# A change to a kernel

A Trainium2 kernel in raw Bass for eight cores. Each change is traced through the code before it is run; then its result is given, and at the end why.

## The inputs

From the reference program:

~~~python
D_MODEL = 1024
BATCH = 8
SEQ = 4096
DEPTH = 2
DEC_BATCH = 8
DEC_SEQ = 64
PAST_LEN = 1024
Q_BLOCK = 128
FOX_HEADS = 8
FOX_HEAD_DIM = 64
FOX_DIM = FOX_HEADS * FOX_HEAD_DIM
CONV_DIM = 512
CONV_WIDTH = 3
GMLP_CHUNK = 128
GMLP_GROUPS = 8
GMLP_DIM = D_MODEL
GMLP_GROUP_DIM = GMLP_DIM // GMLP_GROUPS
MEM_LEN = 256
MEM_HEADS = 4
MEM_HEAD_DIM = 128
MEM_DIM = MEM_HEADS * MEM_HEAD_DIM
D_FF = ((8 * D_MODEL + 3 * 256 - 1) // (3 * 256)) * 256
N_EVEN = (DEPTH + 1) // 2
N_ODD = DEPTH // 2
DEEPNORM_ALPHA = (2 * DEPTH) ** 0.25
DEEPNORM_BETA = (8 * DEPTH) ** -0.25
LN_EPS = 1e-5
EVEN_SPLITS = (FOX_DIM, 2 * FOX_DIM, 3 * FOX_DIM, 3 * FOX_DIM + FOX_HEADS,
               3 * FOX_DIM + FOX_HEADS + CONV_DIM, 3 * FOX_DIM + FOX_HEADS + 2 * CONV_DIM)
EVEN_IN_DIM = 3 * FOX_DIM + FOX_HEADS + 3 * CONV_DIM
def setup_inputs(seed: int = 0) -> dict:
    key = jax.random.key(seed)
    ks = iter(jax.random.split(key, 40))
    nrm = lambda shape, s=1.0: jax.random.normal(next(ks), shape, jnp.float32) * s
    d = D_MODEL
    return {
        'x_prompt': nrm((BATCH, SEQ, d)),
        'x_sample': nrm((DEC_BATCH, DEC_SEQ, d)),
        'cache_fox_k': nrm((N_EVEN, DEC_BATCH, PAST_LEN, FOX_HEADS, FOX_HEAD_DIM)),
        'cache_fox_v': nrm((N_EVEN, DEC_BATCH, PAST_LEN, FOX_HEADS, FOX_HEAD_DIM)),
        'cache_fox_logf': jax.nn.log_sigmoid(nrm((N_EVEN, DEC_BATCH, PAST_LEN, FOX_HEADS)) + 2.5),
        'state_conv': nrm((N_EVEN, DEC_BATCH, CONV_WIDTH - 1, CONV_DIM), 0.5),
        'cache_mem_k': nrm((DEPTH, DEC_BATCH, MEM_LEN, MEM_HEADS, MEM_HEAD_DIM)),
        'cache_mem_v': nrm((DEPTH, DEC_BATCH, MEM_LEN, MEM_HEADS, MEM_HEAD_DIM)),
        'mem_prompt': nrm((BATCH, MEM_LEN, d)),
        'w_in_even': nrm((N_EVEN, d, EVEN_IN_DIM), d ** -0.5),
        'b_forget': jax.random.uniform(next(ks), (N_EVEN, FOX_HEADS), jnp.float32, 1.0, 4.0),
        'conv_w': nrm((N_EVEN, CONV_WIDTH, CONV_DIM), CONV_WIDTH ** -0.5),
        'w_out_even': nrm((N_EVEN, FOX_DIM + CONV_DIM, d), (FOX_DIM + CONV_DIM) ** -0.5 * DEEPNORM_BETA),
        'w_in_odd': nrm((N_ODD, d, 2 * GMLP_DIM), d ** -0.5),
        'b_in_odd': nrm((N_ODD, 2 * GMLP_DIM), 0.02),
        'gmlp_norm_g': 1.0 + nrm((N_ODD, GMLP_DIM), 0.02),
        'gmlp_norm_b': nrm((N_ODD, GMLP_DIM), 0.02),
        'gmlp_w_s': nrm((N_ODD, GMLP_GROUPS, GMLP_CHUNK, GMLP_CHUNK), GMLP_CHUNK ** -0.5),
        'gmlp_b_s': 1.0 + nrm((N_ODD, GMLP_GROUPS, GMLP_CHUNK), 0.02),
        'w_out_odd': nrm((N_ODD, GMLP_DIM, d), GMLP_DIM ** -0.5 * DEEPNORM_BETA),
        'mem_w_q': nrm((DEPTH, d, MEM_DIM), d ** -0.5),
        'mem_w_k': nrm((DEPTH, d, MEM_DIM), d ** -0.5),
        'mem_w_v': nrm((DEPTH, d, MEM_DIM), d ** -0.5),
        'mem_w_o': nrm((DEPTH, MEM_DIM, d), MEM_DIM ** -0.5 * DEEPNORM_BETA),
        'ffn_w_gate': nrm((DEPTH, d, D_FF), d ** -0.5),
        'ffn_w_up': nrm((DEPTH, d, D_FF), d ** -0.5),
        'ffn_w_down': nrm((DEPTH, D_FF, d), D_FF ** -0.5 * DEEPNORM_BETA),
        'ln_g': 1.0 + nrm((DEPTH, 3, d), 0.02),
        'ln_b': nrm((DEPTH, 3, d), 0.02),
    }
~~~

## The kernel

This version passes the check below. Parts that the changes do not touch are left out, as marked.

~~~python
import contextlib
from dataclasses import dataclass
import numpy as np
import concourse.bass as bass
import concourse.mybir as mybir
from concourse.bass_utils import run_bass_kernel_spmd
F32 = mybir.dt.float32
BF16 = mybir.dt.bfloat16
AF = mybir.ActivationFunctionType
ALU = mybir.AluOpType
NTILE = 8
SMP = 8
ALPHA = float((2 * 2) ** 0.25)
EPS = 1e-5
MSC = float(128 ** -0.5)
TOK = 4160
WSPEC = {
    'win0': (1024, 3080), 'wout0': (1024, 1024), 'win1': (1024, 2048), 'wout1': (1024, 1024),
}
for _l in range(2):
    WSPEC[f'mq{_l}'] = (1024, 512); WSPEC[f'mk{_l}'] = (1024, 512); WSPEC[f'mv{_l}'] = (1024, 512)
    WSPEC[f'mo{_l}'] = (512, 1024)
    WSPEC[f'fg{_l}'] = (1024, 2816); WSPEC[f'fu{_l}'] = (1024, 2816); WSPEC[f'fd{_l}'] = (2816, 1024)
BIG = 210944
class Counts:
    def __init__(self, known):
        self.known = known
        self.at = {}
        self.n = {}
        self.bank = {}
    def mark(self, sem, key, by):
        self.n[sem] = self.n.get(sem, 0) + by
        self.at[sem, key] = self.n[sem]
        return by
class Lane:
    def __init__(self, e, name, sems, counts):
        self.e = e
        self.name = name
        self.sems = sems
        self.counts = counts
        self.seen = {}
    def wait_ge(self, sem, key):
        if not self.counts.known:
            return
        v = self.counts.known[sem, key]
        if v > self.seen.get(sem, 0):
            self.seen[sem] = v
            self.e.wait_ge(self.sems[sem], v)
    def done(self, key):
        return self.sems[self.name], self.counts.mark(self.name, key, 1)
    def landed(self, sem, key):
        return self.sems[sem], self.counts.mark(sem, key, 16)
# ... lines 53 to 62 left out
ORDER = [0, SMP, 1, 2, 3, 4, 5, 6, 7]
GORDER = [0, 1, 2, 3, 4, 5, 6, 7, SMP]
TAG = {t: GORDER.index(t) for t in GORDER}
def cols_of(t):
    return (4096, 64) if t == SMP else (t * 512, 512)
FFN_TILES = [(i * 384, 384) for i in range(10)] + [(3840, 320)]
XSEQ = [(t, s) for t in ORDER for s in range(1 if t == SMP else 4)]
XIDX = {k: i for i, k in enumerate(XSEQ)}
XSLOT = {k: i % 2 for i, k in enumerate(XSEQ)}
STGSEQ = [(p, t, s) for t in ORDER for p in ('kt', 'vt') for s in range(1 if t == SMP else 4)]
STGIDX = {k: i for i, k in enumerate(STGSEQ)}
PIECES = [(4096, 64, SMP)] + [(t * 512 + j * 256, 256, t) for t in range(NTILE) for j in range(2)]
# ... lines 75 to 98 left out
        for k, (stage, at) in enumerate(piece_stages(u)):
            places.setdefault(max(18 if u < 3 else 0, int(begin[u] + at * turn)), []).append((begin[u] + at * turn, u, k, stage))
    for u, (_, _, t) in enumerate(PIECES[1:15], 1):
        at = max(begin[u] - 0.5 * turn, 8 * (t + 1) * (t + 2) + 4)
# ... lines 103 to 125 left out
STEPS, ATT, ATT_TAIL = attention_order()
# ... lines 127 to 129 left out
    def norm_of(i):
        at = {3: [('st', i)], 4: [('sub', i, 0)], 5: [('rs', i), ('sub', i, 1)], 6: [('mul', i, 0)], 7: [('mul', i, 1)]}
        for c in range(8):
            at.setdefault(7 + c, []).append(('aff', i, c))
        if l == 0:
            at[15] = [('sp', i)]
        else:
            for s in range(3):
                at[16 + 2 * s] = [('y', i, s)]
        return at
    for i in range(n):
        out.append(('ld', i))
        at = norm_of(i - 1) if i > 0 else {}
# ... lines 143 to 150 left out
def gmlp_order():
    out = []
    last = len(GORDER)
# ... lines 154 to 210 left out
    return out + [('free', 2)], end + [('aff', q, 1, c) for c in range(8)] + [('sp', q)]
def spread(main, fill, first):
    out = list(main[:first])
    rest = main[first:]
    done = 0
    for k, x in enumerate(rest):
        out.append(x)
        upto = (k + 1) * len(fill) // len(rest)
        for stages in fill[done:upto]:
            out += stages if isinstance(stages, list) else [stages]
        done = upto
    return out
# ... lines 223 to 229 left out
    two = lambda stages: [stages[j:j + 2] for j in range(0, len(stages), 2)]
# ... lines 231 to 236 left out
    at = first.index(('g', ('v', 0, 3)))
# ... lines 238 to 247 left out
PLAN = whole_order()
def build_once(known):
    nc = bass.Bass("TRN2", target_bir_lowering=False)
    din = lambda name, shape: nc.dram_tensor(name, list(shape), F32, kind="ExternalInput").ap()
    dout = lambda name, shape: nc.dram_tensor(name, list(shape), F32, kind="ExternalOutput").ap()
# ... lines 253 to 267 left out
    hid = lambda name, shape, dt: nc.dram_tensor(name, list(shape), dt, kind="Internal").ap()
    XD = [hid(f'x_{k}', (128, 8, TOK), F32) for k in range(4)]
    QD = hid('q_d', (128, 4, 4096), BF16); CVD = hid('cv_d', (128, 4, 4096), BF16); ATD = hid('at_d', (128, 4, 4096), BF16)
    MKD = hid('mk_d', (128, 4, 256), BF16); MVD = hid('mv_d', (128, 2, 512), BF16)
    counts = Counts(known)
    es = contextlib.ExitStack()
    with es:
        sb = lambda name, shape, dt: es.enter_context(nc.sbuf_tensor(name, list(shape), dt))
        ident = sb('ident', (128, 128), F32); ident_b = sb('ident_b', (128, 128), BF16)
        colsA = sb('colsA', (128, 96), F32); colsB = sb('colsB', (128, 44), F32)
        inv_b = sb('inv_b', (128, 128), BF16); ones_b = sb('ones_b', (128, 128), BF16)
        big = sb('big', (128, BIG // 2), BF16)
        PS = [es.enter_context(nc.psum_tensor(f'ps{i}', [128, 512], F32)) for i in range(8)]
        def view(off, shape, dt):
            n = int(np.prod(shape))
            a = big[:, off // 2: off // 2 + n] if dt == BF16 else big[:, off // 2: off // 2 + 2 * n].bitcast(F32)
            if len(shape) == 2:
                return a.rearrange("p (a b) -> p a b", a=shape[0])
            if len(shape) == 3:
                return a.rearrange("p (a b c) -> p a b c", a=shape[0], b=shape[1])
            return a
        KT = view(0, (4, 4096), BF16)
# ... lines 290 to 297 left out
        ca = [view(164352 + i * 2048, (512,), F32) for i in range(2)]
        QTst = view(168448, (4, 512), BF16); CVst = view(172544, (4, 512), BF16)
        kcs = view(176640, (8, 512), BF16)
        stg = [view(184832 + i * 2048, (512,), F32) for i in range(4)]
        sS = [view(193024 + i * 2304, (9, 64), F32) for i in range(2)]
        sP = [view(197632 + i * 1152, (9, 64), BF16) for i in range(2)]
        sR = view(199936, (64,), F32)
        tri = view(201216, (128,), F32); onesf = view(201728, (128,), F32)
        lf = view(202240, (32, 8), F32)
        biasb = [view(201216 + i * 1024, (32, 8), F32) for i in range(2)]
        ctok = view(203264, (32, 8), F32); carry = view(204288, (33, 8), F32)
        mask_b = view(205376, (128,), BF16); eight = view(205632, (128,), BF16)
        bfb = view(205888, (8,), F32); lft = view(205952, (4, 8), F32)
        ctok_s = view(206080, (9, 8), F32); carry_s = view(206400, (10, 8), F32); lf_s = view(206720, (9, 8), F32)
        bias_s = view(207040, (9, 8), F32)
        hist = view(207360, (4, 2), F32); hist_s = view(207424, (4, 2), F32)
        T2f = view(207488, (3, 8), F32)
        FR = [view(209152 + i * 64, (4, 4), F32) for i in range(2)]
        catS = view(207616, (8, 64), BF16); QS = view(208640, (4, 64), BF16)
        wout0 = view(65792, (8, 1024), BF16); mq0 = view(82176, (8, 512), BF16); mo0 = view(90368, (4, 1024), BF16)
        mkv = [view(98560 + i * 8192, (8, 512), BF16) for i in range(2)]
        norm1 = Norm((None, view(184704, (2, 256), F32)), view(186752, (512,), F32), view(188800, (512,), F32),
                     view(190848, (512,), BF16), view(191872, (512,), BF16), view(119808, (256,), F32), view(120832, (256,), F32),
                     view(121856, (256,), F32))
        catL = [view(98560 + i * 4096, (8, 256), BF16) for i in range(2)]
# ... lines 323 to 326 left out
        catA = [view(147456 + i * 4096, (4, 512), BF16) for i in range(2)]
        Pb = [view(156032 + i * 2048, (2, 512), BF16) for i in range(4)]
        aug = view(164224, (4, 384), BF16)
        QT = view(167296, (4, 512), BF16)
        QM = view(171392, (4, 256), BF16); OM = view(173440, (4, 256), BF16)
        PM = [view(175488 + i * 1024, (2, 256), BF16) for i in range(2)]
# ... lines 333 to 338 left out
        HT = view(139264, (22, 384), BF16)
# ... lines 340 to 354 left out
        UT = view(108544, (8, 512), BF16); VN = view(116736, (4, 1024), BF16); GT = view(124928, (8, 512), BF16)
# ... lines 356 to 378 left out
        wide = lambda a, k, n: a[:, 0:n].unsqueeze(1).to_broadcast([128, k, n])
        asb = lambda p: p.bitcast(BF16)
        two = lambda p, n: p[:, 0:2 * n].rearrange("p (a b) -> p a b", a=2)
# ... lines 382 to 393 left out
        sems = {n: es.enter_context(nc.semaphore('s_' + n)) for n in names}
        block = es.enter_context(nc.Block())
        def tensor_program(pe):
# ... lines 397 to 399 left out
            def claim(b, key, *by):
                for who, k in freed.get(b, ()):
                    pe.wait_ge(who, k)
                freed[b] = by
                counts.bank[key] = b
                return PS[b]
            def rotate(banks, key, *by):
                i = turn.get(banks, 0)
                turn[banks] = i + 1
                return claim(banks[i % len(banks)], key, *by)
            def chain(out, ks, lhs, rhs, first, last):
                for kc in ks:
                    i = mm(out, lhsT=lhs(kc), rhs=rhs(kc), start=(kc == first), stop=(kc == last))
                return i
            def moments(ln, n, N, banks):
                pe.wait_ge('pool', ('sum', ln))
                b6 = rotate(banks, ('mean', ln), ('dve', ('mu', ln)))
                b7 = rotate(banks, ('msq', ln), ('dve', ('var', ln)))
                mm(b6[:, 0:n], lhsT=inv_b[:, :], rhs=N.sbf[:, 0:n], start=True, stop=True)
                mm(b7[:, 0:n], lhsT=inv_b[:, :], rhs=N.qbf[:, 0:n], start=True, stop=True).then_inc(*pe.done(('st', ln)))
            ALL = tuple(range(8))
            def xpose(i, subs):
                t = ORDER[i]
                sw = 64 if t == SMP else 128
                for s in subs:
                    slot = XSLOT[t, s]
                    pe.wait_ge(f'xi{slot}', ('x', t, s))
                    for half in range(2):
                        ps = rotate(ALL, ('xin', t, s, half), ('act', ('xin', t, s, half)))
                        for q in range(4):
                            c = half * 4 + q
                            last = tr(out=ps[:, q * 128:q * 128 + sw], in_=xin[slot][0:sw, c * 128:(c + 1) * 128], identity=ident[0:sw, 0:sw])
                        last.then_inc(*pe.done(('xin', t, s, half)))
# ... lines 433 to 441 left out
            for i, t in enumerate(ORDER):
# ... lines 443 to 471 left out
                for cc in range(4):
# ... lines 473 to 477 left out
                    if cc == 0:
                        ps = rotate(ALL, ('cum', t), ('dve', ('cum', t)))
                        pe.wait_ge('dve', ('lf', t))
                        if t == SMP:
# ... lines 482 to 484 left out
                            mm(ps[0:64, 128:136], lhsT=tri[0:64, 0:64], rhs=lf_s[0:64, 8, :], start=True, stop=True)
                            mm(ps[:, 136:144], lhsT=onesf[0:64, :], rhs=lf_s[0:64, 8, :], start=True, stop=True).then_inc(*pe.done(('cum', t)))
                        else:
                            mm(ps[:, 0:32], lhsT=tri[:, :], rhs=lf[:, 4 * t:4 * t + 4, :], start=True, stop=True)
                            mm(ps[:, 32:64], lhsT=onesf[:, :], rhs=lf[:, 4 * t:4 * t + 4, :], start=True, stop=True).then_inc(*pe.done(('cum', t)))
                if t == SMP:
                    pe.wait_ge('c_kst', 0)
# ... lines 492 to 496 left out
                    for h in range(9):
                        if h < 8:
# ... lines 499 to 504 left out
                            for b in range(8):
                                mm(pa[:, b * 64:(b + 1) * 64], lhsT=KT[p0:p0 + 64, c, (23 + b) * 128:(24 + b) * 128], rhs=QS[p0:p0 + 64, c, :], start=True, stop=True)
                            mm(pb[0:64, 0:64], lhsT=KT[p0:p0 + 64, c, 3968:4032], rhs=QS[p0:p0 + 64, c, :], start=True, stop=True).then_inc(*pe.done(('ss', h)))
                        if h > 0:
                            c, e_ = (h - 1) // 2, (h - 1) % 2
                            po = rotate(ALL, ('so', h - 1), ('dve', ('scat', h - 1)))
                            pe.wait_ge('c_vc', 0)
# ... lines 512 to 514 left out
                            for b in range(9):
                                kw = 64 if b == 8 else 128
                                p = sP[(h - 1) % 2][0:kw, b, :]
                                mm(po[64 * e_:64 * e_ + 64, 0:64], lhsT=Vs[0:kw, 23 + b, (h - 1) * 64:h * 64], rhs=p, start=(b == 0), stop=(b == 8))
                            for b in range(9):
                                kw = 64 if b == 8 else 128
                                p = sP[(h - 1) % 2][0:kw, b, :]
                                last = mm(po[64 * e_:64 * e_ + 64, 64:128], lhsT=ones_b[0:kw, 0:64], rhs=p, start=(b == 0), stop=(b == 8))
                            last.then_inc(*pe.done(('so', h - 1)))
            SB = ((0, 1), (2, 3))
            FILL = (6, 7)
            hold = {}
            TAIL = (6, 7, 0, 1, 2, 3)
            def fill_bank(u, part, key, *by):
                return rotate(TAIL, key, *by) if u >= 15 else claim(6 + part, key, *by)
            def attention(it):
                kind = it[0]
                if kind == 'S':
                    g = it[1]
                    t, c, b = STEPS[g]
                    qlo = max(0, b - 4 * t) * 128
                    pair = [claim(SB[g % 2][e_], ('s', g, e_), ('act', ('exp', g, e_))) for e_ in range(2)]
                    pe.wait_ge(f'qt{c}', t)
                    for e_ in range(2):
                        p0 = e_ * 64
                        last = mm(pair[e_][:, qlo:512], lhsT=KT[p0:p0 + 64, c, b * 128:(b + 1) * 128], rhs=QT[p0:p0 + 64, c, qlo:512], start=True, stop=(b < 4 * t or qlo >= 384))
                    if b >= 4 * t and qlo < 384:
                        pe.wait_ge('dve', ('aug', t, c))
                        for e_ in range(2):
                            p0 = e_ * 64
                            last = mm(pair[e_][:, qlo:384], lhsT=eight[p0:p0 + 64, :], rhs=aug[p0:p0 + 64, c, qlo:384], start=False, stop=True)
                    last.then_inc(*pe.done(('s', g)))
                elif kind == 'PV':
                    g = it[1]
                    t, c, b = STEPS[g]
                    d = b - 4 * t
                    qlo = max(0, d) * 128
                    pe.wait_ge(*(('dve', ('mask', g)) if d >= 0 else ('act', ('exp', g, 1))))
                    first, end = b in (0, 4 * t), b in (4 * t - 1, 4 * t + 3)
                    part = 'past' if d < 0 else 'now'
                    if first:
                        claim(4, ('o', t, c), ('dve', ('evac', t, c, part)))
                    for e_ in range(2):
                        mm(PS[4][64 * e_:64 * e_ + 64, qlo:512], lhsT=Vs[:, b, c * 128 + 64 * e_:c * 128 + 64 * e_ + 64], rhs=Pb[g % 4][:, e_, qlo:512], start=first, stop=end)
                    if first:
                        claim(5, ('den', t, c), ('dve', ('rec', t, c, part)))
                    for e_ in range(2):
                        last = mm(PS[5][64 * e_:64 * e_ + 64, qlo:512], lhsT=ones_b[:, 0:64], rhs=Pb[g % 4][:, e_, qlo:512], start=first, stop=end)
                    last.then_inc(*pe.done(('pv', g)))
                elif kind == 'wo':
# ... lines 565 to 600 left out
                elif kind == 'sm':
                    _, u, h = it
                    _, n, t = PIECES[u]
                    K = memKTs0 if t == SMP else memKT0
# ... lines 605 to 610 left out
                elif kind == 'om':
                    _, u, h = it
                    _, n, t = PIECES[u]
                    V = memVs0 if t == SMP else memV0
# ... lines 615 to 715 left out
            def gated(it):
# ... lines 717 to 768 left out
                elif kind == 'sm':
                    h = it[2]
                    K = memKTs1 if t == SMP else memKT1
                    pe.wait_ge('act', ('qm1', t, h))
                    pe.wait_ge(*(('act', ('kms', 1)) if t == SMP else ('mk1', 0)))
                    for mb in range(2):
                        ps = rotate(six, ('sm1', t, h, mb), ('act', ('pm1', t, h, mb)))
                        mm(ps[:, 0:n], lhsT=K[:, h, mb * 128:(mb + 1) * 128], rhs=QMg(t)[:, h, 0:n], start=True, stop=True).then_inc(*pe.done(('sm1', t, h, mb)))
                elif kind == 'om':
                    h = it[2]
                    V = memVs1 if t == SMP else memV1
# ... lines 780 to 805 left out
        def scalar_program(act):
            bank = lambda key: PS[counts.bank[key]]
            run = act.e.activation
            def stage(key, n_rows):
                i = STGIDX[key]
                act.wait_ge('pe', key)
                if key[0] == 'vt':
                    act.wait_ge('dve', key)
                if i >= 4:
                    act.wait_ge(f'so{i % 4}', STGSEQ[i - 4])
                act.e.copy(out=stg[i % 4][0:n_rows, :], in_=bank(key)[0:n_rows, :]).then_inc(*act.done(key))
            def square(ln, m, n, x, N, prior):
                act.wait_ge('dve', ('res', ln, m))
                if m >= 2:
                    act.wait_ge('pool', ('qa', ln, max(1, m - 2)))
                elif prior is not None:
                    act.wait_ge('pool', ('sum', prior))
                run(out=N.sq[m % 2][:, 0:n], in_=x[:, m, 0:n], func=AF.Square).then_inc(*act.done(('sq', ln, m)))
            def deviation(ln, n, N):
                act.wait_ge('dve', ('var', ln))
                run(out=N.rstd[:, 0:n], in_=N.var[:, 0:n], func=AF.Ln, bias=EPS).then_inc(*act.done(('lnv', ln)))
                act.wait_ge('act', ('lnv', ln))
                run(out=N.rstd[:, 0:n], in_=N.rstd[:, 0:n], func=AF.Exp, scale=-0.5).then_inc(*act.done(('rstd', ln)))
            def affine(ln, n, x, l, k, c):
                act.wait_ge('dve', ('nrm', ln, c // 4))
                run(out=x[:, c, 0:n], in_=x[:, c, 0:n], func=AF.Identity, bias=lnb(l, k, c), scale=lng(l, k, c)).then_inc(*act.done(('aff', ln, c)))
            def evict_x(i, subs):
                t = ORDER[i]
                sw = 64 if t == SMP else 128
                for s in subs:
                    for half in range(2):
                        act.wait_ge('pe', ('xin', t, s, half))
                        if i > 0:
                            act.wait_ge('x0s', ORDER[i - 1])
                            act.wait_ge('dve', ('xb', ORDER[i - 1], 0 if ORDER[i - 1] == SMP else 3))
                        act.e.copy(out=xTa[:, half * 4:half * 4 + 4, s * 128:s * 128 + sw],
                                   in_=four(bank(('xin', t, s, half))[:, :])[:, :, 0:sw]).then_inc(*act.done(('xin', t, s, half)))
# ... lines 843 to 848 left out
            for i, t in enumerate(ORDER):
# ... lines 850 to 862 left out
                for c in range(4):
                    act.wait_ge('pe', ('k', t, c))
                    act.e.copy(out=KT[:, c, k0:k0 + n], in_=bank(('k', t, c))[:, 0:n]).then_inc(*act.done(('k', t, c)))
                evict_x(i + 1, nxt[0:2]) if nxt else None
                for p in ('kt', 'vt'):
# ... lines 868 to 902 left out
            def mem_out(key):
                j = outs[0]
                outs[0] += 1
                if j >= 4:
                    act.wait_ge(f'mo{j % 4}', j - 4)
                act.e.copy(out=mst_out[j % 4][:, :], in_=bank(key)[:, :]).then_inc(*act.done(key))
            def attention(it):
# ... lines 910 to 913 left out
                elif kind == 'S':
# ... lines 915 to 921 left out
                    for e_ in range(2):
                        h = 2 * c + e_
                        run(out=Pb[g % 4][:, e_, qlo:512], in_=bank(('s', g, e_))[:, qlo:512], func=AF.Exp, bias=biasb[t % 2][:, b, h:h + 1],
                            scale=0.125).then_inc(*act.done(('exp', g, e_)))
                elif kind == 'rc':
                    _, t, c = it
# ... lines 928 to 960 left out
                elif kind == 'mem':
                    _, part, l = it
                    if part == 'k':
                        K = memKT0 if l == 0 else memX[0]
# ... lines 965 to 1002 left out
            def prepare(k):
                if k == 0:
                    act.wait_ge('pe', ('kms', 1))
                    act.e.copy(out=memKTs1[:, :, :], in_=asb(bank(('kms', 1))[:, :]).rearrange("p (c x) -> p c x", c=4)).then_inc(*act.done(('kms', 1)))
                    return
                for j in range(2):
                    act.wait_ge('pe', ('wsT', j))
                    act.e.copy(out=wsT[:, 4 * j:4 * j + 4, :], in_=four(bank(('wsT', j))[:, :])).then_inc(*act.done(('wsT', j)))
            prior = [None]
            def recip(t, h, n):
                r = Rg(t, h)[:, 0:n]
                act.wait_ge('pe', ('om1', t, h))
                if h >= 2:
                    act.wait_ge('dve', ('om1', t, h - 2))
                run(out=r, in_=bank(('dm1', t, h))[:, 0:n], func=AF.Ln).then_inc(*act.done(('dml', t, h)))
                act.wait_ge('act', ('dml', t, h))
                run(out=r, in_=r, func=AF.Exp, scale=-1.0).then_inc(*act.done(('rcm', t, h)))
# ... lines 1020 to 1086 left out
        def vector_program(dve):
# ... lines 1088 to 1090 left out
            def residual(ln, m, n, x):
                dve.wait_ge('pe', ('proj', ln, m))
                stt(out=x[:, m, 0:n], in0=x[:, m, 0:n], scalar=ALPHA, in1=bank(('proj', ln, m))[:, 0:n],
                    op0=ALU.mult, op1=ALU.add).then_inc(*dve.done(('res', ln, m)))
            def moments(ln, n, N):
                dve.wait_ge('pe', ('st', ln))
                copy(out=N.mu[:, 0:n], in_=bank(('mean', ln))[:, 0:n]).then_inc(*dve.done(('mu', ln)))
                dve.wait_ge('dve', ('mu', ln))
                tt(out=N.var[:, 0:n], in0=N.mu[:, 0:n], in1=N.mu[:, 0:n], op=ALU.mult).then_inc(*dve.done(('mm', ln)))
                dve.wait_ge('dve', ('mm', ln))
                tt(out=N.var[:, 0:n], in0=bank(('msq', ln))[:, 0:n], in1=N.var[:, 0:n], op=ALU.subtract).then_inc(*dve.done(('var', ln)))
            def center(ln, n, x, N, h):
                v = x[:, 4 * h:4 * h + 4, 0:n]
                tt(out=v, in0=v, in1=wide(N.mu, 4, n), op=ALU.subtract).then_inc(*dve.done(('sub', ln, h)))
            def scale_up(ln, n, x, N, h):
                v = x[:, 4 * h:4 * h + 4, 0:n]
                dve.wait_ge('act', ('rstd', ln))
                dve.wait_ge('dve', ('sub', ln, h))
                tt(out=v, in0=v, in1=wide(N.rstd, 4, n), op=ALU.mult).then_inc(*dve.done(('nrm', ln, h)))
            def normalize(ln, n, x, N):
                for h in range(2):
                    v = x[:, 4 * h:4 * h + 4, 0:n]
                    tt(out=v, in0=v, in1=wide(N.mu, 4, n), op=ALU.subtract).then_inc(*dve.done(('sub', ln, h)))
                dve.wait_ge('act', ('rstd', ln))
                for h in range(2):
                    v = x[:, 4 * h:4 * h + 4, 0:n]
                    dve.wait_ge('dve', ('sub', ln, h))
                    tt(out=v, in0=v, in1=wide(N.rstd, 4, n), op=ALU.mult).then_inc(*dve.done(('nrm', ln, h)))
            def cast_x(i, subs):
                t = ORDER[i]
                sw = 64 if t == SMP else 128
                for s in subs:
                    dve.wait_ge('act', ('xin', t, s, 1))
                    copy(out=xba[i % 2][:, :, s * 128:s * 128 + sw], in_=xTa[:, :, s * 128:s * 128 + sw]).then_inc(*dve.done(('xb', t, s)))
            cast_x(0, (0, 1, 2, 3))
            for i, t in enumerate(ORDER):
# ... lines 1127 to 1138 left out
                dve.wait_ge('pe', ('f', t))
                dve.wait_ge('bfb', 0)
                tt(out=lt, in0=bank(('f', t))[0:sw, 0:8 * nsub].rearrange("p (a b) -> p a b", a=nsub), in1=bfb[0:sw, :].unsqueeze(1).to_broadcast([sw, nsub, 8]),
                   op=ALU.add).then_inc(*dve.done(('f', t)))
# ... lines 1143 to 1147 left out
                for cc in range(4):
# ... lines 1149 to 1168 left out
                    if cc == 0:
                        dve.wait_ge('pe', ('cum', t))
                        ps = bank(('cum', t))
                        if t == SMP:
# ... lines 1173 to 1180 left out
                            dve.wait_ge('dve', ('cum', t))
                            tt(out=bias_s[:, 0:8, :], in0=wide(carry_s[:, 9, :], 8, 8), in1=ctok_s[:, 0:8, :], op=ALU.subtract)
                            tt(out=bias_s[0:64, 8, :], in0=carry_s[0:64, 9, :], in1=ctok_s[0:64, 8, :], op=ALU.subtract).then_inc(*dve.done('bias_s'))
                        else:
# ... lines 1185 to 1191 left out
                if t == SMP:
                    dve.wait_ge('dve', 'bias_s')
                    for h in range(9):
                        if h < 8:
# ... lines 1196 to 1203 left out
                            dve.wait_ge('act', ('sexp', h))
                            tt(out=sP[k][0:64, 8, :], in0=sP[k][0:64, 8, :], in1=mask_b[0:64, 0:64], op=ALU.mult).then_inc(*dve.done(('smask', h)))
                        if h > 0:
                            g = h - 1
                            c, e_ = g // 2, g % 2
                            lo = 64 * e_
                            ps = bank(('so', g))
                            r = sR[lo:lo + 64, :]
                            dve.wait_ge('pe', ('so', g))
                            if g > 0:
                                dve.wait_ge('dve', ('scat', g - 1))
                            dve.e.reciprocal(out=r, in_=ps[lo:lo + 64, 64:128]).then_inc(*dve.done(('srec', g)))
                            dve.wait_ge('dve', ('srec', g))
                            tt(out=catS[lo:lo + 64, c, :], in0=ps[lo:lo + 64, 0:64], in1=r, op=ALU.mult).then_inc(*dve.done(('scat', g)))
            for j in range(4):
                dve.wait_ge(f'so{j}', [k for k in STGSEQ if STGIDX[k] % 4 == j][-1])
            dve.wait_ge('cvd', 7)
            def mask(g):
                t, c, b = STEPS[g]
                if b >= 4 * t:
                    q0 = (b - 4 * t) * 128
                    p = Pb[g % 4][:, :, q0:q0 + 128]
                    dve.wait_ge('act', ('exp', g, 1))
                    tt(out=p, in0=p, in1=wide(mask_b, 2, 128), op=ALU.mult).then_inc(*dve.done(('mask', g)))
            last_s = {}
            for g, (t, c, b) in enumerate(STEPS):
                last_s[t, c] = g
            def attention(it):
                kind = it[0]
                if kind == 'bias':
                    t = it[1]
                    nb = 4 * t + 4
                    if t >= 2:
                        dve.wait_ge('act', ('exp', last_s[t - 2, 3], 1))
                    if t == 1:
                        dve.wait_ge('lfs', 7)
                    if t > 0:
                        dve.wait_ge('dve', ('frd', t - 1)) if t > 1 else None
                        tt(out=biasb[t % 2][:, 0:nb - 4, :], in0=wide(carry[:, nb - 4, :], nb - 4, 8), in1=ctok[:, 0:nb - 4, :], op=ALU.subtract)
                        for e_ in range(2):
                            half = carry[64 * e_:64 * e_ + 64, :, :].rearrange("p i (c e) -> p i c e", e=2)[:, :, :, e_]
                            last = tt(out=FR[t % 2][64 * e_:64 * e_ + 64, :, :], in0=half[:, nb - 3:nb + 1, :],
                                      in1=half[:, nb - 4, :].unsqueeze(1).to_broadcast([64, 4, 4]), op=ALU.subtract)
                        last.then_inc(*dve.done(('frd', t)))
                    tt(out=biasb[t % 2][:, nb - 4:nb, :], in0=wide(carry[:, nb, :], 4, 8), in1=ctok[:, nb - 4:nb, :], op=ALU.subtract).then_inc(*dve.done(('bias', t)))
                    if t > 0:
                        dve.wait_ge('dve', ('aug', t - 1, 3))
                    tt(out=T2f[:, :, :], in0=carry[:, nb - 3:nb, :], in1=wide(carry[:, nb, :], 3, 8), op=ALU.subtract).then_inc(*dve.done(('t2', t)))
                elif kind == 'aug':
                    _, t, c = it
                    dve.wait_ge('pool', 'augz')
                    dve.wait_ge('dve', ('t2', t))
                    if t > 0:
                        dve.wait_ge('pe', ('s', last_s[t - 1, c]))
                    for e_ in range(2):
                        last = copy(out=aug[64 * e_:64 * e_ + 1, c, :].rearrange("p (i j) -> p i j", i=3),
                                    in_=T2f[64 * e_:64 * e_ + 1, :, 2 * c + e_:2 * c + e_ + 1].to_broadcast([1, 3, 128]))
                    last.then_inc(*dve.done(('aug', t, c)))
                elif kind == 'S':
                    if it[1] > 0:
                        mask(it[1] - 1)
                elif kind == 'PV':
                    g = it[1]
                    t, c, b = STEPS[g]
                    if g == len(STEPS) - 2:
                        mask(g + 1)
                    if b in (4 * t - 1, 4 * t + 3):
                        dve.wait_ge('pe', ('pv', g))
                    if b == 4 * t - 1:
                        dve.wait_ge('act', ('fr', t))
                        dve.wait_ge('dve', ('cat', t, c - 1) if c > 0 else ('cat', t - 1, 3))
                        f = FR[t % 2][:, :, c].unsqueeze(2).to_broadcast([128, 4, 128])
                        tt(out=four(Nu[:, :]), in0=four(bank(('o', t, c))[:, :]), in1=f, op=ALU.mult).then_inc(*dve.done(('evac', t, c, 'past')))
                        tt(out=four(De[:, :]), in0=four(bank(('den', t, c))[:, :]), in1=f, op=ALU.mult).then_inc(*dve.done(('rec', t, c, 'past')))
                    elif b == 4 * t + 3:
                        if (t, c) != (0, 0):
                            dve.wait_ge('dve', ('cat', t, c - 1) if c > 0 else ('cat', t - 1, 3))
                        if t == 0:
# ... lines 1282 to 1343 left out
                elif kind == 'mem' and it[1] == 'v':
                    l = it[2]
                    V = memV0 if l == 0 else memX[1]
# ... lines 1347 to 1373 left out
            def prepare(k):
                if k == 0:
                    return
                dve.wait_ge('bs2', 0)
                for g in range(8):
                    dve.wait_ge('pe', ('rows', g // 4))
                    stt(out=BS2[:, g, :], in0=bank(('rows', g // 4))[:, (g % 4) * 128:(g % 4 + 1) * 128], scalar=gnbcol(g), in1=BS2[:, g, :],
                        op0=ALU.mult, op1=ALU.add).then_inc(*dve.done(('bs2', g)))
            def v_moments(t, s, sw):
                for half in range(2):
                    dve.wait_ge('act', ('vg', t, s))
                    last = dve.e.bn_stats(out=bns[0:sw, s, half, :], in_=vst[s][0:sw, half * 512:(half + 1) * 512])
                last.then_inc(*dve.done(('bn', t, s)))
                dve.wait_ge('dve', ('bn', t, s))
                dve.e.bn_aggr(out=mvar[0:sw, s, :], in_=bns[0:sw, s, :, :]).then_inc(*dve.done(('vm', t, s)))
# ... lines 1389 to 1464 left out
        def pool_program(pool):
            e = pool.e
            tt = e.tensor_tensor
            def wload(i, key, dst, src):
                e.dma_start(out=dst, in_=src).then_inc(*pool.landed(f'wt{i}', key))
            W = {n: W32[n].rearrange("(kc p) m -> p kc m", p=128) for n in WSPEC}
            def add_up(ln, m, n, x, N, own, prior):
# ... lines 1472 to 1488 left out
                   op=ALU.add).then_inc(*pool.done(('sa', ln, m)))
                if m > 1:
                    pool.wait_ge('pool', ('qa', ln, m - 1))
                if own:
                    pool.wait_ge('pool', ('sq', ln, m))
                else:
                    pool.wait_ge('act', ('sq', ln, m))
                q0 = N.sq[0] if (m == 1 and not own) else N.qacc
                tt(out=(N.qbf if m == 7 else N.qacc)[:, 0:n], in0=q0[:, 0:n], in1=sq[:, 0:n], op=ALU.add).then_inc(*pool.done(('sum', ln) if m == 7 else ('qa', ln, m)))
            e.memset(onesf[:], 1.0)
            e.memset(ones_b[:], 1.0)
            e.memset(eight[:], 0.0).then_inc(*pool.done('ones'))
            pool.wait_ge('pool', 'ones')
            e.affine_select(out=ident[:], in_=onesf[:], pattern=[[-1, 128]], compare_op=ALU.is_equal, fill=0.0, base=0, channel_multiplier=1).then_inc(*pool.done('ident'))
            e.affine_select(out=tri[:], in_=onesf[:], pattern=[[1, 128]], compare_op=ALU.is_ge, fill=0.0, base=0, channel_multiplier=-1)
            e.affine_select(out=mask_b[:], in_=ones_b[:], pattern=[[1, 128]], compare_op=ALU.is_ge, fill=0.0, base=0, channel_multiplier=-1).then_inc(*pool.done('sel'))
            pool.wait_ge('pool', 'sel')
            e.memset(eight[0:1, :], 8.0).then_inc(*pool.done('eight0'))
            pool.wait_ge('pool', 'eight0')
            e.memset(eight[64:65, :], 8.0).then_inc(*pool.done('eight'))
            pool.wait_ge('pool', 'eight')
            e.memset(inv_b[:], 1.0 / 1024)
            e.memset(carry[:, 0, :], 0.0)
            e.memset(carry_s[:, 0, :], 0.0)
            e.memset(hist[:, :, :], 0.0)
            pool.wait_ge('pool', 'ident')
            e.tensor_copy(out=ident_b[:], in_=ident[:]).then_inc(*pool.done('masks'))
            for blk, (w0, w) in enumerate([(j * 256, 256) for j in range(6)] + [(1536, 8)] +
                                          [(w0 + 256 * half, 256) for half in range(2) for w0 in (1544, 2568, 2056)]):
# ... lines 1518 to 1520 left out
            pool.wait_ge('dve', ('bg', 7, 3))
            e.memset(aug[:, :, :], 0.0).then_inc(*pool.done('augz'))
            pool.wait_ge('pe', ('bg', 7, 3))
            e.dma_start(out=mst, in_=memp.rearrange("(a p) d -> p a d", p=128)).then_inc(*pool.landed('mst', 0))
# ... lines 1525 to 1534 left out
            def attention(it):
# ... lines 1536 to 1540 left out
                elif kind in ('wo', 'mo') and it[3] == (3 if kind == 'wo' else 1):
# ... lines 1542 to 1554 left out
                    elif prior[0] is not None:
                        pool.wait_ge('pool', ('sum', prior[0]))
                    tt(out=(qacc if m == 0 else sq), in0=pair(m), in1=pair(m), op=ALU.mult).then_inc(*pool.done(('sq', ln, m)))
                    if m > 0:
                        if m == 3 and prior[0] is not None:
                            pool.wait_ge('pe', ('st', prior[0]))
                        if m > 1:
                            pool.wait_ge('pool', ('sa', ln, m - 1))
                        tt(out=sout, in0=(pair(0) if m == 1 else sacc), in1=pair(m), op=ALU.add).then_inc(*pool.done(('sa', ln, m)))
                        pool.wait_ge('pool', ('sq', ln, m))
                        tt(out=qout, in0=qacc, in1=sq, op=ALU.add).then_inc(*pool.done(('sum', ln) if m == 3 else ('qa', ln, m)))
# ... lines 1566 to 1578 left out
                elif kind == 'free':
                    pool.wait_ge('pe', ('pv', len(STEPS) - 1))
                    ffn_weights(pool, 0, 'g', range(1))
                    ffn_weights(pool, 0, 'u', range(1))
# ... lines 1583 to 1611 left out
            def prepare(k):
                if k == 0:
                    return
                for g in range(8):
                    pool.wait_ge('gws', 0)
                    e.affine_select(out=gst[g], in_=gst[g], pattern=[[-1, 128]], compare_op=ALU.is_ge, fill=0.0, base=0, channel_multiplier=1).then_inc(*pool.done('tril'))
            sums = []
            def gated(it):
# ... lines 1620 to 1664 left out
        def ffn_weights(pool, l, part, blocks):
            src = {'g': f'fg{l}', 'u': f'fu{l}', 'd': f'fd{l}'}[part]
            dst, s0 = {'g': (fg, 0), 'u': (fu, 11), 'd': (fd, 22)}[part]
            w = W32[src].rearrange("(kc p) m -> p kc m", p=128)
            for j in blocks:
                pool.e.dma_start(out=dst[:, fdslot(l, j) if part == 'd' else j, :, :], in_=w[:, :, j * 256:(j + 1) * 256]).then_inc(*pool.landed(f'wt{s0 + j}', ('ffn', l, part, j)))
        def ffn_x(pool, l, i):
            c0, n = FFN_TILES[i]
            if i >= 2:
                pool.wait_ge('pe', ('u', l, i - 2, 21))
            pool.e.dma_start(out=xbf[i % 2][:, :, 0:n], in_=XD[1 if l == 0 else 3][:, :, c0:c0 + n]).then_inc(*pool.landed(f'xb{i % 2}', ('ffn', l, i)))
        def gmlp_x(pool, t):
            c0, n = cols_of(t)
            i = TAG[t]
            if i >= 2:
                pool.wait_ge('pe', ('u', GORDER[i - 2], 7))
            need = min(10, (c0 + n - 1) // 384)
            for j in (need, need - 1):
                if j >= 0:
                    pool.wait_ge(f'xs{j % 2}', ('x2', j))
            pool.e.dma_start(out=xbg[i % 2][:, :, 0:n], in_=XD[2][:, :, c0:c0 + n]).then_inc(*pool.landed(f'xb{i % 2}', ('gmlp', t)))
        def gmlp_weights(pool, f):
            W = {n: W32[n].rearrange("(kc p) m -> p kc m", p=128) for n in ('win1', 'wout1', 'mq1', 'mo1')}
# ... lines 1688 to 1702 left out
        def sync_program(sp):
            dma = sp.e.dma_start
            loaded = [0]
            def load_to(k):
                while loaded[0] <= min(k, len(XSEQ) - 1):
                    j = loaded[0]
                    loaded[0] += 1
                    t, s = XSEQ[j]
                    tok0, n = cols_of(t)
                    sw = 64 if t == SMP else 128
                    if j >= 2:
                        sp.wait_ge('pe', ('xin',) + XSEQ[j - 2] + (1,))
                    src = xs if t == SMP else xp[tok0 + s * 128:tok0 + s * 128 + sw, :]
                    dma(out=xin[j % 2][0:sw, :], in_=src).then_inc(*sp.landed(f'xi{j % 2}', ('x', t, s)))
            def spill_x0(i):
                t = ORDER[i]
                tok0, n = cols_of(t)
                sp.wait_ge('act', ('xin', t, 0 if t == SMP else 3, 1))
                dma(out=XD[0][:, :, tok0:tok0 + n], in_=xTa[:, :, 0:n]).then_inc(*sp.landed('x0s', t))
# ... lines 1722 to 1728 left out
            load_to(3)
            dma(out=bfb, in_=b_forget[0:1, :].partition_broadcast(128)).then_inc(*sp.landed('bfb', 0))
            dma(out=lf_s[:, 0:8, :], in_=cfl.rearrange("(a p) d -> p a d", p=128)).then_inc(*sp.landed('c_lf', 0))
            for cc in range(4):
                dma(out=hist_s[:, cc, :], in_=sconv[:, cc * 128:(cc + 1) * 128].rearrange("j p -> p j"), allow_slow_non_contiguous=True).then_inc(*sp.landed('c_hist', cc))
            load_to(5)
            spill_x0(0)
            for i, t in enumerate(ORDER):
# ... lines 1737 to 1762 left out
                if t in (SMP, 7):
                    for cc in range(4):
                        dma(out=(css if t == SMP else csp)[:, cc * 128:(cc + 1) * 128].rearrange("j p -> p j"), in_=(hist_s if t == SMP else hist)[:, cc, :],
                            allow_slow_non_contiguous=True).then_inc(*sp.landed('css', (t, cc)))
            last_s = {}
            for g, (t, c, b) in enumerate(STEPS):
# ... lines 1769 to 1774 left out
            def attention(it):
                kind = it[0]
                if kind == 'qt':
                    _, t, c = it
                    if t > 0:
                        sp.wait_ge('pe', ('s', last_s[t - 1, c]))
                    dma(out=QT[:, c, :], in_=QD[:, c, t * 512:(t + 1) * 512]).then_inc(*sp.landed(f'qt{c}', t))
                elif kind == 'cs':
                    t = it[1]
# ... lines 1784 to 1908 left out
        def _(e):
            tensor_program(Lane(e, 'pe', sems, counts))
        @block.scalar
        def _(e):
            scalar_program(Lane(e, 'act', sems, counts))
        @block.vector
        def _(e):
            vector_program(Lane(e, 'dve', sems, counts))
        @block.gpsimd
        def _(e):
            pool_program(Lane(e, 'pool', sems, counts))
        @block.sync
        def _(e):
            sync_program(Lane(e, 'sp', sems, counts))
    return nc, counts
def build_program():
    _, counted = build_once({})
    return build_once(counted.at)[0]
# ... lines 1927 to 1955 left out
_CACHE = {}
def kernel(**inputs):
# ... lines 1958 to 1963 left out
    R = res.results
# ... lines 1965 to 1981 left out
~~~

## The check

Each version is built for the chip and then run in the instruction-level simulator with its race detector on. The run must end, and the outputs must be finite and agree with the reference within bounds. A version can fail by a data race, a semaphore race, a deadlock, NaN or inf, wrong values, a read of memory that it has not written, or a refusal by the build. The simulator fills memory that was never written with NaN and refuses most reads of bytes that still belong to an earlier tile.

## Change 1, to the kernel above

~~~diff
--- before.py
+++ after.py
@@ -307,7 +307,7 @@
         biasb = [view(201216 + i * 1024, (32, 8), F32) for i in range(2)]
         ctok = view(203264, (32, 8), F32); carry = view(204288, (33, 8), F32)
         mask_b = view(205376, (128,), BF16); eight = view(205632, (128,), BF16)
-        bfb = view(205888, (8,), F32); lft = view(205952, (4, 8), F32)
+        neg_b = view(210432, (128,), BF16); bfb = view(205888, (8,), F32); lft = view(205952, (4, 8), F32)
         ctok_s = view(206080, (9, 8), F32); carry_s = view(206400, (10, 8), F32); lf_s = view(206720, (9, 8), F32)
         bias_s = view(207040, (9, 8), F32)
         hist = view(207360, (4, 2), F32); hist_s = view(207424, (4, 2), F32)
@@ -537,19 +537,24 @@
                     pe.wait_ge(f'qt{c}', t)
                     for e_ in range(2):
                         p0 = e_ * 64
-                        last = mm(pair[e_][:, qlo:512], lhsT=KT[p0:p0 + 64, c, b * 128:(b + 1) * 128], rhs=QT[p0:p0 + 64, c, qlo:512], start=True, stop=(b < 4 * t or qlo >= 384))
+                        last = mm(pair[e_][:, qlo:512], lhsT=KT[p0:p0 + 64, c, b * 128:(b + 1) * 128], rhs=QT[p0:p0 + 64, c, qlo:512], start=True, stop=(b < 4 * t))
                     if b >= 4 * t and qlo < 384:
                         pe.wait_ge('dve', ('aug', t, c))
                         for e_ in range(2):
                             p0 = e_ * 64
-                            last = mm(pair[e_][:, qlo:384], lhsT=eight[p0:p0 + 64, :], rhs=aug[p0:p0 + 64, c, qlo:384], start=False, stop=True)
+                            last = mm(pair[e_][:, qlo:384], lhsT=eight[p0:p0 + 64, :], rhs=aug[p0:p0 + 64, c, qlo:384], start=False, stop=False)
+                    if b >= 4 * t:
+                        for half in range(2):
+                            for e_ in range(2):
+                                p0 = 64 * ((e_ + half) % 2)
+                                last = mm(pair[e_][:, qlo:qlo + 128], lhsT=ident_b[p0:p0 + 64, :], rhs=neg_b[p0:p0 + 64, :], start=False, stop=(half == 1))
                     last.then_inc(*pe.done(('s', g)))
                 elif kind == 'PV':
                     g = it[1]
                     t, c, b = STEPS[g]
                     d = b - 4 * t
                     qlo = max(0, d) * 128
-                    pe.wait_ge(*(('dve', ('mask', g)) if d >= 0 else ('act', ('exp', g, 1))))
+                    pe.wait_ge('act', ('exp', g, 1))
                     first, end = b in (0, 4 * t), b in (4 * t - 1, 4 * t + 3)
                     part = 'past' if d < 0 else 'now'
                     if first:
@@ -1218,13 +1223,6 @@
             for j in range(4):
                 dve.wait_ge(f'so{j}', [k for k in STGSEQ if STGIDX[k] % 4 == j][-1])
             dve.wait_ge('cvd', 7)
-            def mask(g):
-                t, c, b = STEPS[g]
-                if b >= 4 * t:
-                    q0 = (b - 4 * t) * 128
-                    p = Pb[g % 4][:, :, q0:q0 + 128]
-                    dve.wait_ge('act', ('exp', g, 1))
-                    tt(out=p, in0=p, in1=wide(mask_b, 2, 128), op=ALU.mult).then_inc(*dve.done(('mask', g)))
             last_s = {}
             for g, (t, c, b) in enumerate(STEPS):
                 last_s[t, c] = g
@@ -1259,14 +1257,9 @@
                         last = copy(out=aug[64 * e_:64 * e_ + 1, c, :].rearrange("p (i j) -> p i j", i=3),
                                     in_=T2f[64 * e_:64 * e_ + 1, :, 2 * c + e_:2 * c + e_ + 1].to_broadcast([1, 3, 128]))
                     last.then_inc(*dve.done(('aug', t, c)))
-                elif kind == 'S':
-                    if it[1] > 0:
-                        mask(it[1] - 1)
                 elif kind == 'PV':
                     g = it[1]
                     t, c, b = STEPS[g]
-                    if g == len(STEPS) - 2:
-                        mask(g + 1)
                     if b in (4 * t - 1, 4 * t + 3):
                         dve.wait_ge('pe', ('pv', g))
                     if b == 4 * t - 1:
@@ -1498,9 +1491,11 @@
             e.memset(onesf[:], 1.0)
             e.memset(ones_b[:], 1.0)
             e.memset(eight[:], 0.0).then_inc(*pool.done('ones'))
+            zero_b = eight[:]
             pool.wait_ge('pool', 'ones')
             e.affine_select(out=ident[:], in_=onesf[:], pattern=[[-1, 128]], compare_op=ALU.is_equal, fill=0.0, base=0, channel_multiplier=1).then_inc(*pool.done('ident'))
             e.affine_select(out=tri[:], in_=onesf[:], pattern=[[1, 128]], compare_op=ALU.is_ge, fill=0.0, base=0, channel_multiplier=-1)
+            e.affine_select(out=neg_b[:], in_=zero_b, pattern=[[1, 128]], compare_op=ALU.is_ge, fill=-30000.0, base=0, channel_multiplier=-1)
             e.affine_select(out=mask_b[:], in_=ones_b[:], pattern=[[1, 128]], compare_op=ALU.is_ge, fill=0.0, base=0, channel_multiplier=-1).then_inc(*pool.done('sel'))
             pool.wait_ge('pool', 'sel')
             e.memset(eight[0:1, :], 8.0).then_inc(*pool.done('eight0'))
~~~

### Trace

1. The hunks, in order.
- Views: `neg_b = view(210432, (128,), BF16)` is added, bytes 210432 to 210688 of `big`, 256 bytes per partition.
- Tensor `'S'`: the score matmul's `stop` becomes `b < 4 * t` and the aug matmul's becomes False. On diagonal steps four K=64 matmuls (`ident_b` against `neg_b`) write columns `qlo:qlo+128` of both `pair` banks.
- Tensor `'PV'`: the wait becomes `('exp', g, 1)` for every step.
- Vector: `mask(g)` and its two call sites go, and with them the `('mask', g)` increments.
- Pool: `zero_b = eight[:]`, and a select that fills `neg_b`.

2. Space and aliasing of `neg_b`. `BIG` is 210944, so the end at 210688 is inside. Printed neighbours: `T2f` ends at 207584, `catS` at 208640, `QS` at 209152, and `FR[1]` runs 209216 to 209280. Views in the left-out lines 290-297, 323-326, 333-338, 340-354 and 356-378 are not shown, so a hidden overlap can be neither seen nor excluded. No printed view reaches 210432.

3. Is `neg_b` the right triangle? The pattern `[[1, 128]]` with `channel_multiplier=-1` and `is_ge` keeps the input where j - p >= 0 and fills -30000 elsewhere. A score tile has keys on partitions (`lhsT=KT`) and queries on columns, so key p > query j gets the fill. This is the orientation of `mask_b`.

4. Is `zero_b` still zero when it is read? `e.memset(eight[:], 0.0)` increments `'ones'`, and Pool waits on `'ones'` before the selects. The first write of 8.0, `e.memset(eight[0:1, :], 8.0)`, follows `pool.wait_ge('pool', 'sel')`. `'sel'` is incremented by the `mask_b` select, issued after the `neg_b` select. The Trainium skill's GPSIMD page says that each core starts N+1 only when its own share of N is finished, and that an instruction completes when all cores are done. So `'sel'` covers the earlier select on every core, and it closes this write-after-read.

5. Does the Tensor engine see `neg_b` and `ident_b` written? `ident_b` is copied last and increments `'masks'`, after the waits on `'sel'`, `'eight0'` and `'eight'`. The Tensor engine's wait on it lies in left-out lines. Printed evidence of ordering by attention time: on diagonal steps with `qlo < 384` it waits on `('dve', ('aug', t, c))`, and the Vector branch for that waits on `('pool', 'augz')`, a Pool count incremented after `'masks'`. For c=0, t=0 the steps b=0..2 come with this wait. It stands before the mask matmuls in those steps. The step with `qlo == 384` skips it, but the same (t, c) already passed it if b runs upward; `attention_order` is partly left out. The chain covers `neg_b` and `ident_b` together.

6. Arithmetic, first trip t=0, b=0, `qlo` = 0. The score covers 0:512 and aug 0:384. Half 0 gives bank e0 rows p0=0 and bank e1 rows p0=64; half 1 swaps them. For each bank the two products add `neg_b` on output rows 0-63 and on 64-127, zero elsewhere because `ident_b` has zeros there. Middle trip, b = 4t+2: columns 256:384. Last, b = 4t+3: columns 384:512, no aug. The mask lands on the diagonal block each time. After `scale=0.125` a masked value is near -3750, and Exp gives 0, as the product with `mask_b` did. Operands are bf16 and finite, with partition starts 0 and 64, output M=128.

7. Flags. Only the score matmul has `start=True` and it covers `qlo:512`, so the later columns have their bits set and accumulate. Does it matter that columns past `qlo+128` end without `stop`? The Trainium skill's PSUM page says that `last_mm` has no effect on the chip. The prior code also ended 384:512 without a stop on b=4t. How the builder treats it beyond that is not printed, but that form already occurred.

8. Can two matmuls from different row tiles collide in one bank? The order is A (rows 0-63, bank e0), B (rows 64-127, bank e1), C (rows 64-127, bank e0), D (rows 0-63, bank e1). No semaphore separates A from C or B from D. The PSUM page says that different row tiles may not write one bank at the same time and that software must order them. Before this change each bank had one row tile, which is why `eight` has a row 0 and a row 64. The skill's TensorE page says that matmuls start and end in program order. C needs the rows that B is streaming through, so C follows B's stream; A started before B, has the same 128 columns, and ends no later. D starts after C, hence after B. So the alternation `(e_ + half) % 2` leaves A/C and B/D apart in time. Before A, the last writers of the banks are score or aug, each on its own bank's row tile. A detector that demands a semaphore rather than queue order would still object, so this is left as a risk.

9. Removed waits. `PV` needed `mask` only because Vector rewrote `Pb`. With no rewrite, `('exp', g, 1)` is the last writer of `Pb[g % 4]`, and `('exp', g, 0)` precedes it on Scalar's strict FIFO. Vector's lost waits on `exp` could have ordered other Vector work. `'bias'` has its own `('exp', last_s[t - 2, 3], 1)`, `'aug'` its own `('s', last_s[t - 1, c])`, and evacuation its own `('pv', g)` and `('fr', t)`. `Lane.wait_ge` recomputes `seen`, so these emit where no higher count has been waited for already. Waits in left-out parts of `attention` are unseen. No printed line still names `('mask', g)`.

10. Bank release. `claim` frees the pair on `('exp', g, e_)`. The `('s', g)` increment now sits on D, the last matmul, which completes after all earlier ones, so Scalar's Exp reads finished banks if its unseen wait is on `('s', g)`.

11. Weighing. No certain fault follows. The riskiest new access is matmul C into bank e0 from rows 64-127 after A from rows 0-63, closed by `p0 = 64 * ((e_ + half) % 2)` together with in-order matmuls. A strict row-tile check and a hidden view at 210432 are the residual risks. The forecast is a pass, with a data race as the next likeliest.

Verdict before the run: it passes the check (chance of passing: 62 in 100).

### Result

The version failed with a data race.

~~~text
PsumBankConflict: PSUM bank conflict (core 0): PE WRITE(ps0) and the earlier PE WRITE(ps0) both use PSUM bank 0, partitions 0-31, and nothing orders them: the earlier instruction is PE instruction #2771 and engine PE is only synchronized with PE instructions through #2766. PSUM collision: two Tensor Engine matmuls from different row tiles (stationary operands at SBUF partitions 0 and 64, tiling mode 64x128) write the same PSUM bank quadrant (partitions 0-127 and 0-127) without ordering. The PE array runs different row tiles of one tiling mode concurrently; on trn2 this is NRT error 1004 (PSUM_COLLISION) at 4 or more fp32 columns per matmul and silently wrong sums at 1-2 columns.
Prior Instruction I-3241 :  PE Matmult out=[dt.float32@ps0_set:[[512, 128], [1, 128]]] in=[dt.bfloat16@big_set+105216:[[105472, 64], [1, 128]], dt.bfloat16@ident_b_set:[[128, 64], [1, 128]]] start_tensor_calc=False stop_tensor_calc=False tile_size=(64, 128) tile_position=(0, 0) 
Current Instruction I-3243 :  PE Matmult out=[dt.float32@ps0_set:[[512, 128], [1, 128]]] in=[dt.bfloat16@big_set+6855424:[[105472, 64], [1, 128]], dt.bfloat16@ident_b_set+8192:[[128, 64], [1, 128]]] start_tensor_calc=False stop_tensor_calc=True tile_size=(64, 128) tile_position=(64, 0) 
~~~

## Trying a fix

The message says that two Tensor writes to ps0, partitions 0-127, have no ordering: PE is synchronized only through #2766, and the earlier write is #2771. I-3241 reads `ident_b` and `neg_b` from partition 0 (element offset 105216, byte 210432). I-3243 reads both from partition 64 (8192 is 64 * 128). They are halves 0 and 1 for `e_ = 0`. The line `p0 = 64 * ((e_ + half) % 2)` sends both row tiles of mode 64x128 into one bank. Issue order, on which step 8 leaned, does not separate concurrent row tiles. Bank e1 has the same fault mirrored, also against its score. A repair must keep two row tiles of one mode out of a bank. One K=128 product adds the whole triangle; a semaphore would keep the split and need extra counts.

~~~diff
--- before.py
+++ after.py
@@ -545,8 +545,6 @@
                             last = mm(pair[e_][:, qlo:384], lhsT=eight[p0:p0 + 64, :], rhs=aug[p0:p0 + 64, c, qlo:384], start=False, stop=False)
                     if b >= 4 * t:
-                        for half in range(2):
-                            for e_ in range(2):
-                                p0 = 64 * ((e_ + half) % 2)
-                                last = mm(pair[e_][:, qlo:qlo + 128], lhsT=ident_b[p0:p0 + 64, :], rhs=neg_b[p0:p0 + 64, :], start=False, stop=(half == 1))
+                        for e_ in range(2):
+                            last = mm(pair[e_][:, qlo:qlo + 128], lhsT=ident_b[:, :], rhs=neg_b[:, :], start=False, stop=True)
                     last.then_inc(*pe.done(('s', g)))
                 elif kind == 'PV':
~~~

Each bank now gets its score and aug from one 64-row tile, then one full-array product, so no two row tiles of one mode meet. The sample path already mixes K=128 with K=64 in one accumulating bank (`po`, b=8), and that passed. The sum and the columns are unchanged, and `('s', g)` still sits on the last matmul. Remaining risks are a hidden view over `neg_b` and an ordering that the removed `mask` waits supplied in left-out lines. Chance of passing: 83 in 100.

The patched version passed the check.

The pass confirms that one full-array product per bank removes the reported conflict and still masks correctly; it was not run on a chip. The patch cures the fault and keeps the masking on the Tensor engine, giving up only the split into concurrent half-array products. "A repair must keep two row tiles of one mode out of a bank" is too strong: a wait between them would also order them. At `qlo` = 384 there is no aug matmul.

## Why change 1 failed

The rule that decides, from the PSUM page of the Trainium skill: different row tiles may not write one bank × quadrant at the same time, and software has to order them. The page measures error 1004 at four or more columns; these writes have 128. Whether the matmul issued between them always separates them on a chip was not run. Before the change each bank's score and aug shared one row tile.

The trace in hindsight. Step 8 found the pair and the governing sentence, then argued it away: "leaves A/C and B/D apart in time". It took in-order start and completion for exclusion. The TensorE page of the Trainium skill gives starts about 4 ns apart for different row groups. No wait stands between the four `mm` calls in the printed loop, so the rule already settled the case. Step 8 even foresaw a detector that would object, yet step 11 ranked that below a pass. Step 11's "No certain fault follows" and its "closed by" rest on the same argument and fall with it.

The possible hidden view at 210432 from step 2 did not surface: the patched version keeps `neg_b` there and passes.

To carry over. When a change adds matmuls that write one PSUM bank, in the same columns or in others, list the stationary operand's start partition and row count of each. Two different row tiles of one tiling mode in one bank × quadrant need a wait or an explicit drain between them, and matmul program order does not replace it. Where the two halves only sum, one full-array matmul avoids the pair.
